# A change to a kernel

A Trainium2 kernel in raw Bass. Each change is traced through the code before it is run; then its result is given, and at the end why.

## The inputs

From the reference program:

~~~python
D_MODEL = 2048
BATCH = 1
SEQ = 256
DEPTH = 2
D_MIX = D_MODEL
GROUP = D_MIX // 4
MLA_HEADS = 4
MLA_NOPE = 128
MLA_ROPE = 64
MLA_V = GROUP // MLA_HEADS
MLA_QK = MLA_NOPE + MLA_ROPE
Q_LORA = 512
KV_LORA = 256
ROPE_BASE = 10000.0
ATT_BLOCK = 128
SC_WIDTH = GROUP
SC_K = 3
CF_WIDTH = GROUP
CF_K = 31
RET_HEADS = 4
RET_DV = GROUP // RET_HEADS
RET_DK = RET_DV // 2
RET_CHUNK = 128
D_FF = 5632
FFN_K = 3
PLE_DIM = 256
EPS = 1e-6
IN_SIZES = (Q_LORA, KV_LORA, MLA_ROPE,
            SC_WIDTH, SC_WIDTH, SC_WIDTH,
            CF_WIDTH, CF_WIDTH,
            RET_HEADS * RET_DK, RET_HEADS * RET_DK,
            RET_HEADS * RET_DV, RET_HEADS * RET_DV)
N_IN = sum(IN_SIZES)
F32 = jnp.float32
D_MIX_2 = D_MODEL
N_GROUPS = 4
GROUP_W = D_MIX_2 // N_GROUPS
HEAD_DIM = 128
N_HEADS = GROUP_W // HEAD_DIM
DIFF_QK_DIM = HEAD_DIM // 2
MOBA_BLOCK = 256
MOBA_TOPK = 3
MOBA_Q_CHUNK = 64
GLA_DK = HEAD_DIM // 2
GLA_DV = HEAD_DIM
GLA_RANK = 16
GLA_TAU = 16.0
Q_BLOCK = 128
def setup_inputs(seed=0):
    out = dict(first_inputs(seed))
    for name, value in second_inputs(seed + 1).items():
        if name != "x":
            out[name + "_2"] = value
    return out
def setup_inputs(seed=0):
    import zlib
    import numpy as np
    out = dict(_drawn_inputs(seed))
    spreads = {}
    factors = {'g_qa': 8.0,
     'g_kva': 8.0,
     'g_qn': 8.0,
     'g_kn': 8.0,
     'g_cf_ln': 5.729,
     'b_cf_ln': 6.252,
     'g_ret': 6.941,
     'g_ffn': 2.857,
     'g_pe': 8.0,
     'norm_g_2': 4.63,
     'fox_fb_2': 64.0,
     'diff_lam_2': 6.033,
     'diff_norm_g_2': 8.0,
     'gla_ba_2': 5.877,
     'gla_norm_g_2': 8.0,
     'final_norm_g_2': 7.635}
    for name, (base, spread) in spreads.items():
        noise = np.random.default_rng([zlib.crc32(name.encode()), seed]).standard_normal(out[name].shape)
        drawn = base * np.exp(spread * noise) if base else spread * noise
        out[name] = jnp.asarray(drawn.astype(out[name].dtype))
    for name, factor in factors.items():
        out[name] = (out[name] * factor).astype(out[name].dtype)
    return out
~~~

## The kernel

This version passes the check below. Parts that the changes do not touch are left out, as marked.

~~~python
from contextlib import ExitStack
import numpy as np
import concourse.bass as bass
from concourse import mybir
F32 = mybir.dt.float32
F32R = mybir.dt.float32r
I32 = mybir.dt.int32
ALU = mybir.AluOpType
ACT = mybir.ActivationFunctionType
AX = mybir.AxisListType.X
P = 128
T = 256
GROUP = 512
D = 2048
DC = D // P
L = 2
# ... lines 17 to 24 left out
RAW = 4
# ... lines 26 to 34 left out
    for base in range(0, P, group):
# ... lines 36 to 43 left out
    for base in range(0, P, group):
# ... lines 45 to 119 left out
    def add(key, name, l, kt, m, count, cols, k0=0):
# ... lines 121 to 152 left out
    return key[0] in ("zq", "zkr", "cfg", "cfa", "wo", "up", "down", "pg", "wout", "gla", "misc", "fox", "diff", "moba", "gates")
# ... lines 154 to 160 left out
def slabs_of(w, kt, m, cols, k0):
    if cols == [None]:
        w, cols = misc_columns(w), [0]
    if isinstance(cols[0], list):
        w, cols = np.concatenate([w[:, c:c + n] for c, n in cols[0]], 1), [0]
    rows = w[k0 * P:(k0 + kt) * P].reshape(kt, P, -1)
    return np.stack([rows[:, :, c:c + m].transpose(1, 0, 2).reshape(P, kt * m) for c in cols])
class Run:
    def __init__(self, slabs, kt, m, count, src, loop, first):
        self.slabs, self.kt, self.m, self.count, self.src, self.loop = slabs, kt, m, count, src, loop
        self.first = first
# ... lines 172 to 176 left out
def _build(nc, d, out, ctx):
    def sb(name, shape, dt=F32):
        return ctx.enter_context(nc.sbuf_tensor(name, shape, dt))
    x = sb("x", [P, DC, T])
    H = sb("H", [P, DC, 2 * T], F32R)
    area_raw = nc.sbuf_tensor("raw", [P, RAW, 2048], F32)
    raw = area_raw.__enter__()
    area_raw.__exit__(None, None, None)
    wlo = sb("wlo", [P, RAW, 2048], F32R)
    whi = sb("whi", [P, RAW, 2048], F32R)
# ... lines 187 to 192 left out
    g_qk = sb("g_qk", [P, L])
    trig = sb("trig", [P, 4, T])
    neglam = sb("neglam", [P, L])
    lamv = sb("lamv", [P, 8])
    wa2 = trig[0:16, 0:L, :]
    pT_hl = sb("pT_hl", [P, L, 2, 2 * T], F32R)
# ... lines 199 to 219 left out
    area_cq = nc.sbuf_tensor("cq", [P, 6, 2 * T], F32R)
    cq = area_cq.__enter__()
    area_cq.__exit__(None, None, None)
    area.__exit__(None, None, None)
    G = ctx.enter_context(nc.sbuf_tensor("G", [P, 2, GC, 2 * T], F32R))
    ctx.enter_context(nc.sbuf_tensor("rest_of_y", [P, 48 * T - 2 * GC * 2 * T], F32))
    bank = [ctx.enter_context(nc.psum_tensor(f"bank{b}", [P, 512], F32)) for b in range(4)]
    pS = ctx.enter_context(nc.psum_tensor("pS", [P, 512], F32))
    pT = ctx.enter_context(nc.psum_tensor("pT", [P, 512], F32))
    pO = ctx.enter_context(nc.psum_tensor("pO", [P, 512], F32))
    pX = ctx.enter_context(nc.psum_tensor("pX", [P, 512], F32))
    aux = [pS, pT, pO, pX]
    sems = {}
    def S(name):
        if name not in sems:
            sems[name] = ctx.enter_context(nc.semaphore(name))
        return sems[name]
    def C(name, a=0, b=None):
        at, w = CONST_AT[name]
        return cst[:, at + a:at + (w if b is None else b)]
# ... lines 240 to 243 left out
    HANDED = ("wo", "pg", "wout", "rg", "gates")
    runs, by, h_free = [], {}, {}
    sources = {"qn": cq, "qr": cq, "kv": cq[:, 4:6, :]}
    for key, _, _, kt, m, count, _, _ in slab_table():
        src = sources.get(key[0], H)
        if key[0] == "down":
            src = G[:, key[2] % 2]
        elif key[0] == "pe":
# ... lines 252 to 258 stand in the diff
        if key[0] in HANDED:
            h_free[key] = 3 * len(h_free)
        runs.append(by[key])
    def run_of(n):
        for r in runs:
            if r.first <= n < r.first + r.count:
                return r
        return None
    def groups(eng, r, tail):
        full = (r.count - max(tail, r.tail)) // 4 if r.loop else 0
# ... lines 269 to 276 left out
        for k in range(4 * full, r.count):
            yield k // 4, k % 4
    def at_run(r, i, j, ahead=0):
        return run_of(r.first + 4 * i + j + ahead) if isinstance(i, int) else r
    Y_ORDER = [list(range(DC)),
               [0, 1, 2, 3, 4, 5, 6, 7, 8, 9, 12, 13, 14, 15, 10, 11]]
    FIRST = (("zq", 0), ("zkr", 6), ("cfg", 7), ("cfa", 11), ("kv", 15), ("qn", 16), ("qr", 17), ("ret", 18),
             ("sc", 26), ("rg", 38))
    STAGES = [key for key, _ in FIRST]
    product = y[:, 12:12 + TAP_RING, :]
    MIXED = (("gla", 0), ("misc", 8), ("fox", 9), ("diff", 21), ("moba", 33), ("gates", 45))
    CHUNK = {"gla": 0, "fox": 8, "diff": 20, "moba": 0, "gates": 12}
# ... lines 289 to 291 left out
    fox_at = slice(32, 32 + 2 * HEADS)
    fox_f, fox_ln, fox_cum = sqacc[fox_at, :], sqtmp[fox_at, :], rstd[fox_at, :]
    fox_keys = z[fox_at, 0:HEADS, :]
    SWAP_8 = list(range(8, 16)) + list(range(8)) + list(range(16, 32))
    SWAP_16 = list(range(16, 32)) + list(range(16))
    def following(l):
        return ("g_mix", 1) if l == 0 else ("norm_g_2", 0)
    def advance(beside, stages=2):
        for _ in range(stages if beside is not None else 0):
            next(beside, None)
    def finish(beside):
        for _ in beside:
# ... lines 304 to 306 left out
    def _(sp):
# ... lines 308 to 311 left out
        for r in runs:
            for i, j in groups(sp, r, 0):
                n = r.first + j
                slot = n % RAW
                if not (isinstance(i, int) and n + 4 * i < RAW):
                    sp.wait_ge(S("slab_done"), n + 4 * i - RAW + 1)
                if isinstance(i, int) and n + 4 * i == 0:
                    continue
                src = r.slabs[bass.ds(4 * i + j, 1)].rearrange("a p w -> p (a w)")
                sp.dma_start(raw[:, slot, 0:r.kt * r.m], src).then_inc(S(f"raw{slot}"), 16)
# ... lines 322 to 327 left out
    def _(pool):
# ... lines 329 to 335 left out
        def square_sum(final, chunks=DC):
# ... lines 337 to 342 left out
            for c in range(chunks):
# ... lines 344 to 349 left out
                if c:
                    pool.wait_ge(S("pool_sq"), done["sq"])
                    ins = pool.tensor_tensor(sqacc[:], sqacc[:], sqtmp[:], ALU.add)
                    if c < chunks - 1:
# ... lines 354 to 359 left out
        def activations(l, g):
            r = by["up", l, g]
            base = (l * NG + g) * GC
            pool.wait_ge(S("square_sum"), done["norm"])
            for i, j in groups(pool, r, 2):
                if j % 2 == 0:
                    continue
# ... lines 367 to 373 left out
                pool.tensor_tensor(gg[:, T:2 * T], act_f[:], gg[:, 0:T].bitcast(F32),
                                   ALU.subtract).then_inc(S("g_ready"), 1)
        for l in range(L):
# ... lines 377 to 388 left out
            square_sum(slab_of(("wo", l)))
# ... lines 390 to 394 left out
        for l in range(L):
# ... lines 396 to 414 left out
    @block.tensor
    def _(pe):
        cnt = {}
# ... lines 418 to 426 stand in the diff
                    pe.wait_ge(S("evac"), n + 4 * i - 3)
                if free is not None:
                    free(j)
                b = bank[n % 4]
                for at in range(r.kt):
                    k = at if order is None else order[at]
                    if at == r.kt * 6 // 8:
                        advance(beside, 1)
                    if base is not None and at == r.kt // 2:
                        (within_first if key[0] in STAGES else within_slab)(key[1], base + 4 * i + j)
                    if operand is not None and j == 0 and (i == 0 if isinstance(i, int) else r.loop):
                        operand(k)
                    w = slice(k * r.m, (k + 1) * r.m)
                    if streams_both(key):
                        pe.matmul(b[0:r.m, :], whi[:, n % RAW, w], r.src[:, k, :], start=at == 0, stop=False)
                    else:
                        pe.matmul(b[0:r.m, 0:T], whi[:, n % RAW, w], r.src[:, k, 0:T], start=at == 0, stop=False)
                        pe.matmul(b[0:r.m, 0:T], whi[:, n % RAW, w], r.src[:, k, T:2 * T], start=False, stop=False)
                    last = pe.matmul(b[0:r.m, 0:T], wlo[:, n % RAW, w], r.src[:, k, 0:T], start=False,
                                     stop=at == r.kt - 1)
                    if key[0] in HANDED and isinstance(i, int) and 4 * i + j == r.count - 1 and at in (3, 7, 11):
                        last.then_inc(S("h_free"), 1)
                last.then_inc(S("slab_done"), 1)
                advance(beside, 1)
                if base is not None:
                    (behind_first if key[0] in STAGES else after_slab)(key[1], base + 4 * i + j)
        def both_units(l):
            r = by["pe", l]
            for u in range(2):
                n = r.first + u
# ... lines 457 to 464 stand in the diff
                            w = slice(8 * P * k + P * (2 * p + o), 8 * P * k + P * (2 * p + o + 1))
                            pe.matmul(dst, whi[:, n % RAW, w], r.src[:, k, 0:T], start=k == 0, stop=False,
                                      skip_group_check=True)
                            pe.matmul(dst, whi[:, n % RAW, w], r.src[:, k, T:2 * T], start=False, stop=False,
                                      skip_group_check=True)
                            last = pe.matmul(dst, wlo[:, n % RAW, w], r.src[:, k, 0:T], start=False, stop=k == 1,
                                             skip_group_check=True)
                    last.then_inc(S("slab_done" if p == 3 else "pe_out"), 1)
        def norm_sum():
            k = nth("norm")
            if k == 1:
                pe.wait_ge(S("x_squares"), 3)
# ... lines 477 to 482 left out
        def norm_beside(late=0):
            for _ in range(1 + late):
                yield
            norm_sum()
            yield
        def gate_norm(l):
            yield
            pe.wait_ge(S("evac"), by["pe", l].first + 2)
            norm_sum()
            yield
        def h_ready(base):
            return lambda c: pe.wait_ge(S("h_ready"), base + c + 1)
        def y_ready(base, block_):
            return lambda c: pe.wait_ge(S("h_ready"), base + Y_ORDER[block_].index(c) + 1)
        def pair_unit(key, banks, free):
# ... lines 498 to 500 left out
            pe.wait_ge(S("lo_ready"), n + 1)
            for p in range(outs // 2):
                pe.wait_ge(*free[p])
                b = bank[banks[p]]
                for o in range(2):
                    dst = b[:, o * T:(o + 1) * T]
                    for k in range(r.kt):
                        w = slice(r.m * k + P * (2 * p + o), r.m * k + P * (2 * p + o + 1))
                        pe.matmul(dst, whi[:, n % RAW, w], r.src[:, k, 0:T], start=k == 0, stop=False,
                                  skip_group_check=True)
                        pe.matmul(dst, whi[:, n % RAW, w], r.src[:, k, T:2 * T], start=False, stop=False,
                                  skip_group_check=True)
                        last = pe.matmul(dst, wlo[:, n % RAW, w], r.src[:, k, 0:T], start=False, stop=k == r.kt - 1,
                                         skip_group_check=True)
                last.then_inc(S("slab_done" if 2 * p + 2 == outs else "unit_out"), 1)
        def lora_sums(l):
            pe.wait_ge(S("lora_sq"), l + 1)
            for first, count, src in ((0, 4, w4[:, 0:4, :]), (2, 2, z[:, 12:14, :])):
                for t in range(2):
                    for c in range(count):
                        last = pe.matmul(pX[:, first + t:first + t + 1], src[:, c, t * P:(t + 1) * P], ones[:, 0:1],
                                         start=c == 0, stop=c == count - 1, skip_group_check=True)
            last.then_inc(S("lora_sums"), 1)
        def spread(places):
            pe.wait_ge(S("inverted"), nth("spread"))
            for dst, c in places:
                last = pe.matmul(dst, inv_rms[:, c:c + 1].to_broadcast([P, P]), C("ident"),
                                 start=True, stop=True, skip_group_check=True)
            last.then_inc(S("spread"), 1)
        def key_sums(l):
            pe.wait_ge(S("key_sq"), l + 1)
            for t in range(2):
                tok = slice(t * P, (t + 1) * P)
                pe.matmul(pX[:, 4 * t:4 * t + 4], z[0:64, 6, tok], ones[0:64, 0:4], start=True, stop=False,
                          skip_group_check=True)
                for h in range(HEADS):
                    last = pe.matmul(pX[:, 4 * t + h:4 * t + h + 1], w4[:, h, tok], ones[:, 0:1], start=False,
                                     stop=True, skip_group_check=True)
            last.then_inc(S("key_sums"), 1)
        def query_sums(l):
            pe.wait_ge(S("query_sq"), 2 * (l + 1))
            for t in range(2):
                tok = slice(t * P, (t + 1) * P)
                for p in range(2):
                    pe.matmul(pT[:, 4 * t + 2 * p:4 * t + 2 * p + 2], rstd[:, p * T + t * P:p * T + (t + 1) * P],
                              C("halves"), start=True, stop=False, skip_group_check=True)
                    for h in (2 * p, 2 * p + 1):
                        last = pe.matmul(pT[:, 4 * t + h:4 * t + h + 1], w4[:, h, tok], ones[:, 0:1], start=False,
                                         stop=True, skip_group_check=True)
            last.then_inc(S("query_sums"), 1)
        def turn_halves(lhs, srcs, to):
            for o, src in enumerate(srcs):
                last = pe.matmul(to[:, o * T:(o + 1) * T], lhs, src, start=True, stop=True, skip_group_check=True)
# ... lines 554 to 567 left out
        def ret_scores(l, h):
# ... lines 569 to 574 left out
            pe.matmul(pT[:, T:384], rk[:, P:T], rq[:, P:T], start=False, stop=True,
                      skip_group_check=True).then_inc(S("ret_scores"), 1)
# ... lines 577 to 622 left out
        def gla_levels(l, c, i):
# ... lines 624 to 631 left out
            for v in (2 * i, 2 * i + 1, 8)[0:3 if i == 3 else 2]:
                half = (LEVELS + (0,))[v]
                for e in range(2):
# ... lines 635 to 638 left out
                    if half >= 32:
                        for s in range(0, T, 2 * half):
                            kk, row = s // P, s % P
                            c0 = s + half if kk == 0 else T + s + half - P
                            last = pe.matmul(coarse[row:row + half, c0:c0 + half], ke[:, s:s + half],
                                             qe[:, s + half:s + 2 * half], start=False, stop=True,
                                             skip_group_check=True)
# ... lines 646 to 653 left out
        def gla_weighted(l, c):
            pe.wait_ge(S("gla_soft"), 2 * (2 * l + c + 1))
            pe.wait_ge(S("gla_mid"), 2 * l + c + 1)
            for e in range(2):
# ... lines 658 to 661 left out
                last = pe.matmul(right[:, 384:512], v[:, P:T], p[:, T:384], start=False, stop=True,
                                 skip_group_check=True)
# ... lines 664 to 684 left out
        def behind_first(l, s):
# ... lines 686 to 757 left out
        def after_slab(l, s):
            if s == 8:
                pe.wait_ge(S("evac"), by["gla", l].first + 8)
# ... lines 761 to 784 left out
            if 30 <= s < 38:
                h, u = (s - 30) // 2, s % 2
                pe.wait_ge(S("rope_pair"), 8 * l + (2 if h < 2 else 4))
                half = slice(64 * u, 64 * u + 64)
# ... lines 789 to 808 left out
            if 45 <= s < 49:
                h = s - 45
                scores([(z[:, h, :], z[:, 4 + h, :])], (S("rope_pair"), 8 * l + 8))
# ... lines 812 to 818 stand in the diff
            pe.wait_ge(S("cq_ready"), l + 1)
            pair_unit(("kv", l), [(n + p) % 4 for p in range(4)], [(S("evac"), n - 3 + p) for p in range(4)])
            pair_unit(("qn", l), [n % 4, (n + 1) % 4], [(S("unit_taken"), 4 * l + 1 + p) for p in range(2)])
            behind_first(l, 16)
            pair_unit(("qr", l), [(n + 2) % 4], [(S("unit_taken"), 4 * l + 3)])
            behind_first(l, 17)
            run(("ret", l), None, None, 18, free=lambda j, l=l, n=n: pe.wait_ge(
                *((S("unit_taken"), 4 * l + 4) if j else (S("evac"), n + 1))))
# ... lines 827 to 846 stand in the diff
            run(("wout", l), y_ready(hbase, 1), order=Y_ORDER[1])
            hbase += DC
        pe.wait_ge(S("square_sum"), nth("norm") - 1)
        for t in range(2):
            pe.matmul((pS, pT)[t][:, 0:1], sqacc[:, t * P:(t + 1) * P], ones[:, 0:1], start=True, stop=False,
                      skip_group_check=True)
        pe.wait_ge(S("last_square"), 1)
        for t in range(2):
            last = pe.matmul((pS, pT)[t][:, 0:1], w4[:, 0, t * P:(t + 1) * P], ones[:, 0:1], start=False, stop=True,
                             skip_group_check=True)
        last.then_inc(S("last_sums"), 1)
        pe.wait_ge(S("last_inverse"), 1)
        for t in range(2):
            last = pe.matmul(pX[:, t * P:(t + 1) * P], inv_rms[:, t:t + 1].to_broadcast([P, P]), C("ident"),
                             start=True, stop=True, skip_group_check=True)
        last.then_inc(S("last_spread"), 1)
    @block.scalar
    def _(act):
# ... lines 865 to 872 left out
        def split_hi(r, i, j, ahead):
            rr = at_run(r, i, j, ahead)
            if rr is None:
                return
            n = r.first + j + ahead
            if ahead and isinstance(i, int) and n + 4 * i == AHEAD:
                return
            w = rr.kt * rr.m
            act.wait_ge(S(f"raw{n % RAW}"), 16 * (n // RAW + 1 + i))
            act.activation(whi[:, n % RAW, 0:w], raw[:, n % RAW, 0:w], ACT.Copy).then_inc(S("hi_ready"), 1)
        def run(key, beside=None, base=None, last=None):
            r = by[key]
            for i, j in groups(act, r, AHEAD):
                if not (isinstance(i, int) and r.first + j + 4 * i == 0):
                    act.wait_ge(S("slab_done"), r.first + j + 4 * i)
                handing = last is not None and isinstance(i, int) and 4 * i + j == r.count - 1
                if handing:
                    last(0, 12)
                    yield i, j
                    last(12, DC)
                split_hi(r, i, j, AHEAD)
                if handing:
                    continue
                if base is not None:
                    (beside_first if key[0] in STAGES else beside_slab)(key[1], base + 4 * i + j)
                yield i, j
                advance(beside)
            act.wait_ge(S("slab_done"), r.first + r.count)
        def root(dst, src, mean):
            act.activation(dst, src, ACT.Sqrt, scale=mean, bias=eps[:]).then_inc(S("root"), 1)
# ... lines 903 to 905 left out
        def h_hi(src, name, base):
            for c in range(DC):
                if name:
                    act.wait_ge(S(name), base + c + 1)
                act.activation(H[:, c, 0:T], src(c), ACT.Copy).then_inc(S("h_hi"), 1)
        def x_hi(g, l, name, base, lo=0, hi=DC, handed=None):
            for c in range(lo, hi):
                if handed is not None:
                    r = by[handed]
                    act.wait_ge(*((S("h_free"), h_free[handed] + c // 4 + 1) if c < (10 if handed[0] == "wout" else 12)
                                  else (S("slab_done"), r.first + r.count)))
                act.wait_ge(*((S(f"x_in{c // 4}"), 16) if name == "x_in" else (S(name), base + c + 1)))
                act.activation(H[:, c, 0:T], x[:, c, :], ACT.Copy, scale=col(g, l, c)).then_inc(S("h_hi"), 1)
# ... lines 919 to 926 left out
        def take_values(chunk, frm):
            act.wait_ge(S("values_turned"), nth("values"))
            act.activation(z[:, chunk:chunk + 2, :].rearrange("p a t -> p (a t)"), frm[:], ACT.Copy).then_inc(S("values"), 1)
        def take_head_probs():
            act.wait_ge(S("probs_turned"), nth("take"))
            act.wait_ge(S("head_pv"), nth("v") - 1)
            act.activation(probT[:], pT[:, 0:384], ACT.Copy).then_inc(S("probT"), 1)
        def take_o(dst):
            act.wait_ge(S("head_pv"), cnt["v"])
            act.activation(dst, pO[:, 0:T], ACT.Copy).then_inc(S("o_taken"), 1)
        def squares(dst, src, name, wait):
            act.wait_ge(*wait)
            act.activation(dst, src, ACT.Square).then_inc(S(name), 1)
        def beside_first(l, s):
# ... lines 941 to 944 left out
            if s == 5:
                squares(w4[:], z[:, 0:4, :], "lora_part", (S("evac"), by["zq", l].first + 6))
# ... lines 947 to 957 left out
            if s == 8:
                act.wait_ge(S("lora_f32"), l + 1)
                act.activation(cq[:, :, 0:T], z[:, 0:6, :], ACT.Copy).then_inc(S("cq_hi"), 1)
# ... lines 961 to 992 left out
            if s == 37:
                squares(z[:, 16:20, :], z[:, 24:28, :], "cf_sq", (S("cf_centred"), 4 * (l + 1)))
            if s == 38:
                act.wait_ge(S("cf_sums"), l + 1)
                act.activation(inv_rms[:, 0:2], pX[:, 0:2], ACT.Sqrt, scale=1.0 / 512, bias=eps[:]).then_inc(S("root"), 1)
            if s == 40:
                for c in range(4):
                    act.wait_ge(S("cf_scaled"), 4 * l + c + 1)
                    act.activation(y[:, 8 + c, :], z[:, 24 + c, :], ACT.Silu,
                                   bias=col("b_cf_ln", l, c)).then_inc(S("cf_y"), 1)
            if 38 <= s:
                act.wait_ge(S("evac"), by["rg", l].first + s - 37)
                act.activation(z[:, 12 + s - 38, :], z[:, 12 + s - 38, :], ACT.Silu).then_inc(S("silu"), 1)
            if s == 40:
                act.wait_ge(S("evac"), by["sc", l].first + 12)
                act.wait_ge(S("cf_y"), 4 * (l + 1))
                for c in range(12):
                    act.wait_ge(S("h_free"), h_free["rg", l] + c // 4 + 1)
                    act.activation(H[:, c, 0:T], y[:, c, :], ACT.Copy).then_inc(S("h_hi"), 1)
            if s == 41:
                for c in range(12, 16):
                    act.wait_ge(S("ret_gated"), 4 * l + c - 11)
                    act.wait_ge(S("slab_done"), by["rg", l].first + 4)
                    act.activation(H[:, c, 0:T], y[:, c, :], ACT.Copy).then_inc(S("h_hi"), 1)
            if 13 <= s < 29:
                advance(tapping[-1], 4 if s < 28 else 100)
        def tap_products(l):
            for c in POOL_CF:
# ... lines 1021 to 1025 left out
                for s in range(1, 31):
# ... lines 1027 to 1029 left out
                    act.activation(product[:, n % TAP_RING, s:T], u[:, 0:T - s], ACT.Copy,
                                   scale=col("w_cf", l, (30 - s) * 4 + c)).then_inc(S("cf_product"), 1)
                    yield
        def set_up():
            act.wait_ge(S("angles"), 4)
# ... lines 1035 to 1043 stand in the diff
            act.wait_ge(S("evac"), r.first)
            for p in range(pairs):
                act.wait_ge(S("unit_out"), 4 * key[1] + (p if key[0] == "kv" else 3) + 1)
                b = bank[(by["kv", key[1]].first + p) % 4]
                act.activation(z[:, chunk + 2 * p:chunk + 2 * p + 2, :].rearrange("p a t -> p (a t)"), b[:],
                               ACT.Copy).then_inc(S("unit_taken"), 1)
# ... lines 1050 to 1062 left out
        def gla_mid(pair):
# ... lines 1064 to 1066 left out
            for e in range(2):
                last = act.activation(soft[:, e, P:T], (pS, pT)[e][:, P:T], ACT.Copy, scale=0.125)
            last.then_inc(S("gla_mid"), 1)
        def gla_take(l, c):
            act.wait_ge(S("gla_pv"), 2 * l + c + 1)
            for e in range(2):
                left, right = ((pS, pT), (pX, pO))[e]
                act.activation(y[:, 12 + 2 * c + e, 0:P], left[:, 384:512], ACT.Copy)
                last = act.activation(y[:, 12 + 2 * c + e, P:T], right[:, 384:512], ACT.Copy)
# ... lines 1076 to 1082 left out
        def silu(l, first, count, done):
            act.wait_ge(S("evac"), by["gates", l].first + done)
            act.activation(z[:, first:first + count, :], z[:, first:first + count, :],
# ... lines 1086 to 1136 left out
        def y_split(l, k):
            act.wait_ge(S("y_gated"), 16 * l + (k + 5 if k < 10 else k - 9 if k < 14 else k + 1))
            c = Y_ORDER[1][k]
            act.activation(H[:, c, 0:T], y[:, c, :], ACT.Copy).then_inc(S("h_hi"), 1)
        def scaled_outputs(lo, hi):
            for c in range(lo, hi):
                act.wait_ge(S("evac"), by["wout", L - 1].first + c + 1)
                if c == DC - 1:
                    act.activation(w4[:, 0, :], x[:, c, :], ACT.Square).then_inc(S("last_square"), 1)
                act.activation(z[:, c, :], x[:, c, :], ACT.Copy,
                               scale=col("final_norm_g_2", 0, c)).then_inc(S("scaled_x"), 1)
        act.dma_start(cols[:], d["cols"]).then_inc(S("cols_in"), 16)
        r0 = runs[0]
# ... lines 1150 to 1165 stand in the diff
                if key == "kv":
                    unit(("kv", l), 3, 8)
                if key == "qn":
                    unit(("qn", l), 1, 0)
                for _ in run((key, l), None, base):
                    pass
            for _ in run(("wo", l), last=lambda lo, hi, l=l: x_hi("g_ffn", l, "evac", by["wo", l].first, lo, hi, ("wo", l))):
                pass
            for g in range(NG + 1):
                if g < NG:
                    base = (l * NG + g) * GC
                    for i, j in run(("up", l, g)):
                        pair = base + 2 * i + j // 2
                        if g == 0 and isinstance(i, int) and i == 0 and j == 0:
                            norm()
                        if j % 2 == 0:
                            act.wait_ge(S("evac"), by["up", l, g].first + 4 * i + j + 1)
                            act.activation(tmp[:, 2, :], tmp[:, 1, :], ACT.Silu).then_inc(S("gate_silu"), 1)
                        else:
                            act.wait_ge(S("act_f32"), 1 + pair + 1)
                            act.activation(G[:, g % 2, bass.ds(2 * i + j // 2, 1), 0:T].rearrange("p a t -> p (a t)"),
                                           act_f[:], ACT.Copy).then_inc(S("g_hi"), 1)
                if g:
                    def handing(lo, hi, l=l):
                        x_hi("g_pe", l, "evac", by["down", l, NG - 1].first, lo, hi)
                    for _ in run(("down", l, g - 1), last=handing if g == NG else None):
                        pass
# ... lines 1193 to 1199 stand in the diff
                if isinstance(i, int) and i == 0 and j == 0:
                    norm()
                act.wait_ge(S("evac"), by["pg", l].first + 4 * i + j + 1)
                act.activation(tmp[:, 1, :], tmp[:, 0, :], ACT.Sigmoid).then_inc(S("pe_gate"), 1)
            norm()
        act.wait_ge(S("probT"), 8 * L)
# ... lines 1206 to 1208 left out
        for l in range(L):
            for key, base in MIXED:
                for _ in run((key, l), None, base):
# ... lines 1212 to 1214 left out
            handing = scaled_outputs
            if l == 0:
                def handing(lo, hi):
                    x_hi("norm_g_2", 1, "evac", by["wout", 0].first, lo, hi, ("wout", 0))
            for _ in run(("wout", l), last=handing):
# ... lines 1220 to 1227 left out
    def _(dve):
# ... lines 1229 to 1236 left out
        def split_lo(r, i, j, ahead):
            rr = at_run(r, i, j, ahead)
            if rr is None:
                return
            n = r.first + j + ahead
            if ahead and isinstance(i, int) and n + 4 * i == AHEAD:
                return
            w = rr.kt * rr.m
            dve.wait_ge(S("hi_ready"), n + 4 * i + 1)
            dve.tensor_tensor(wlo[:, n % RAW, 0:w], raw[:, n % RAW, 0:w], whi[:, n % RAW, 0:w].bitcast(F32),
                              ALU.subtract).then_inc(S("lo_ready"), 1)
# ... lines 1248 to 1260 stand in the diff
                if base is not None:
                    (after_first if key[0] in STAGES else after_split)(key[1], base + 4 * i + j)
                advance(beside)
        def folded(dst, b, m=P):
            return dve.tensor_reduce(dst, b[0:m, :].rearrange("p (h t) -> p t h", h=2), AX, ALU.add)
        def to_z(key, chunk, m=P, scaled=True, beside=None, base=None, taps=None):
            for i, j, b in run(key, beside, base):
                advance(taps, 0 if 4 * i + j == 0 else 2)
# ... lines 1269 to 1271 left out
                    dve.tensor_tensor(o, o, rms[0:m, :], ALU.mult).then_inc(S("evac"), 1)
                elif scaled:
                    dve.tensor_tensor(o, b[0:m, 0:T], rms[0:m, :], ALU.mult).then_inc(S("evac"), 1)
                else:
                    dve.tensor_copy(o, b[0:m, 0:T]).then_inc(S("evac"), 1)
# ... lines 1277 to 1285 left out
        def x_lo(g, l, lo=0, hi=DC):
            h0 = DC * ((cnt["h"] if lo else nth("h")) - 1)
            for c in range(lo, hi):
                dve.wait_ge(S("h_hi"), h0 + c + 1)
                dve.scalar_tensor_tensor(H[:, c, T:2 * T], x[:, c, :], col(g, l, c), H[:, c, 0:T].bitcast(F32),
                                         ALU.mult, ALU.subtract).then_inc(S("h_ready"), 1)
        def scaled(dst, b, m=P):
            return dve.tensor_tensor(dst, b[0:m, 0:T], rms[0:m, :], ALU.mult)
        def y_lo(block_, lo, hi):
            for k in range(lo, hi):
                c = Y_ORDER[block_][k]
                dve.wait_ge(S("h_hi"), DC * cnt["h"] + k + 1)
                dve.tensor_tensor(H[:, c, T:2 * T], y[:, c, :], H[:, c, 0:T].bitcast(F32),
                                  ALU.subtract).then_inc(S("h_ready"), 1)
        def residual(key, last=None):
            for i, j, b in run(key, last=last):
                xc = x[:, bass.ds(4 * i + j, 1), :].rearrange("p a t -> p (a t)")
                link_in_loop(dve.tensor_tensor(xc, xc, b[:, 0:T], ALU.add), i, j)
                dve.tensor_tensor(xc, xc, b[:, T:2 * T], ALU.add).then_inc(S("evac"), 1)
# ... lines 1305 to 1309 left out
        def loops_end(r, per=1):
            cnt["looplink"] = cnt.get("looplink", 0) + r.count * per
# ... lines 1312 to 1319 left out
        def probs(lam=None, unit=0):
            if lam is None:
# ... lines 1322 to 1368 left out
        def lora_low(l):
            dve.wait_ge(S("cq_hi"), l + 1)
            dve.tensor_tensor(cq[:, :, T:2 * T], z[:, 0:6, :], cq[:, :, 0:T].bitcast(F32),
                              ALU.subtract).then_inc(S("cq_ready"), 1)
# ... lines 1373 to 1376 left out
        def key_rope(l):
            dve.wait_ge(S("rotated"), nth("rot"))
            dve.wait_ge(S("trig"), 1)
            dve.scalar_tensor_tensor(small2[:], small[:], col("g_kn", l, 1), trig[:, 0, :], ALU.mult, ALU.mult)
            link(dve.tensor_tensor(tmp[:, 1, :], pO[:, 0:T], trig[:, 1, :], ALU.mult))
            link(dve.tensor_tensor(small2[:], small2[:], tmp[:, 1, :], ALU.add), "key_rope")
        def keys_scaled(l):
            dve.wait_ge(S("spread"), nth("spread"))
            dve.wait_ge(S("g_qk"), l + 1)
            for p, px in enumerate((pX, pO)):
# ... lines 1387 to 1389 left out
                for e in range(2):
                    half = slice(64 * e, 64 * e + 64)
                    ins = dve.tensor_tensor(z[half, 6 + p, :], small2[half, :], px[half, e * T:(e + 1) * T], ALU.mult)
            ins.then_inc(S("keys_scaled"), 1)
        def query_turned(l):
# ... lines 1395 to 1397 left out
            cos, sin = (trig[:, a, :].rearrange("p (a t) -> p a t", a=1).to_broadcast([P, 2, T]) for a in range(2))
# ... lines 1399 to 1427 left out
            dve.tensor_tensor(y[:, 12 + h, :], y[:, 12 + h, :], z[:, 12 + h, :], ALU.mult).then_inc(S("ret_gated"), 1)
        def after_first(l, s):
            if l == 0 and 2 <= s < 12:
# ... lines 1431 to 1439 stand in the diff
            if s == 7:
                lora_scaled(l)
            if s == 8:
# ... lines 1443 to 1455 left out
            if s in (23, 24):
                first = 16 + 2 * (s - 23)
                rope_two(z[:, first:first + 2, :], trig[:, 2, :], trig[:, 3, :], pX)
# ... lines 1459 to 1484 left out
        def decay_logs(l):
            dve.wait_ge(S("fox_ln"), l + 1)
            dve.wait_ge(S("decay_ln"), l + 1)
            dve.scalar_tensor_tensor(fox_f, fox_f, 0.0, fox_ln, ALU.min, ALU.subtract).then_inc(S("fox_log"), 1)
            for c in range(2):
                link(dve.scalar_tensor_tensor(tmp[:, c, :], tmp[:, c, :], 0.0, w4[:, c, :], ALU.min, ALU.subtract))
# ... lines 1491 to 1508 left out
        def level_diffs(c, i, n):
            if n:
                dve.wait_ge(S("level_ready"), n)
            for u in range(2):
# ... lines 1513 to 1515 left out
                ins = dve.tensor_tensor(decays[:, u, :].rearrange("p (n w) -> p n w", w=2 * half), cum, ref, ALU.subtract)
# ... lines 1517 to 1552 left out
        def gated(l, first, gate, count, scale=1.0):
# ... lines 1554 to 1617 left out
        def setup():
# ... lines 1619 to 1626 left out
            for g in range(2):
                link(dve.tensor_scalar(tmp[:, 2, :], z[:, 23, :], inv[:, g:g + 1], None, ALU.mult))
                for s, shift in ((0, 0.25), (1, 0.0)):
                    a, nn, r = tmp[:, 2, :], tmp[:, 3, :], trig[:, 2 * g + s, :]
                    link(dve.tensor_scalar(nn, a, 1.0 / (2 * PI), shift, ALU.mult, ALU.add))
                    link(dve.tensor_scalar(nn, nn, magic, None, ALU.add))
                    link(dve.tensor_scalar(nn, nn, magic, None, ALU.subtract))
# ... lines 1634 to 1641 left out
            for l in range(L):
# ... lines 1643 to 1645 left out
            yield
        def setup_end():
            dve.wait_ge(S("lam_exp"), 1)
            for l in range(L):
# ... lines 1650 to 1661 stand in the diff
        dve.wait_ge(S("cols_in"), 16)
        x_lo("g_mix", 0)
        split_lo(r0, 0, 1, 0)
        split_lo(r0, 0, 2, 0)
        for a, b, n in ((0, 4, 2), (8, 12, 4), (0, 8, 0)):
# ... lines 1667 to 1672 stand in the diff
                if key == "zq":
                    to_z((key, l), 0, base=base)
                else:
                    for i, j, b in run((key, l), None, base):
                        link(folded(small[:], b))
                        dve.tensor_tensor(small[:], small[:], rms[:], ALU.mult).then_inc(S("evac"), 1)
            to_z(("cfg", l), 8, base=7)
            taps = cf_taps(l)
            for i, j, b in run(("cfa", l), None, 11):
                c = 4 * i + j
                dve.wait_ge(S("cf_gate"), 4 * l + c + 1)
                link(folded(z[:, 28 + c, :], b))
# ... lines 1685 to 1691 stand in the diff
                    dve.tensor_copy(z[:, chunk:chunk + 2, :].rearrange("p a t -> p (a t)"),
                                    bank[at % 4][:]).then_inc(S("evac"), 1)
                    advance(taps, 3)
            to_z(("ret", l), 16, base=18, taps=taps)
            for i, j, b in run(("sc", l), None, 26):
# ... lines 1697 to 1703 stand in the diff
                    c = k - 8
                    link(scaled(tmp[:, 3, :], b))
                    u, o = z[:, 8 + c, :], tmp[:, 2, :]
                    link(dve.tensor_tensor(u, u, tmp[:, 3, :], ALU.mult))
# ... lines 1708 to 1711 left out
                    dve.tensor_tensor(y[:, 4 + c, :], y[:, 4 + c, :], o, ALU.mult).then_inc(S("evac"), 1)
            to_z(("rg", l), 12, base=38)
            nth("h")
            residual(("wo", l), lambda lo, hi, l=l: x_lo("g_ffn", l, lo, hi))
            for g in range(NG + 1):
                if g < NG:
                    base = (l * NG + g) * GC
                    wc = col_at["w_ffn_conv", l] + g * GC
                    for i, j, b in run(("up", l, g)):
# ... lines 1721 to 1726 left out
                        dve.wait_ge(S("evac"), by["up", l, g].first + 4 * i + j)
                        if g == 0 and isinstance(i, int) and i == 0 and j == 0:
# ... lines 1729 to 1735 left out
                                                 ALU.mult, ALU.add).then_inc(S("evac"), 1)
                    loops_end(by["up", l, g], 4)
                if g:
# ... lines 1739 to 1745 stand in the diff
                k = 4 * i + j
                if isinstance(i, int) and i == 0 and j == 0:
                    inverse()
                link_in_loop(folded(tmp[:, 0, :], b), i, j, 2, 0)
                dve.tensor_tensor(tmp[:, 0, :], tmp[:, 0, :], rms[:], ALU.mult).then_inc(S("evac"), 1)
# ... lines 1751 to 1755 left out
            loops_end(by["pg", l], 2)
            inverse()
        for l in range(L):
            for key, base in MIXED:
                if key == "misc":
                    for i, j, b in run((key, l), None, base):
                        link(folded(small[0:64, :], b, 64))
                        dve.tensor_tensor(small[0:64, :], small[0:64, :], rms[0:64, :], ALU.mult).then_inc(S("evac"), 1)
# ... lines 1764 to 1777 left out
def kernel(**inputs):
# ... lines 1779 to 1782 left out
    slabs = {slab_name(key): slabs_of(inputs[name][l], kt, m, cols, k0)
             for key, name, l, kt, m, count, cols, k0 in slab_table()}
    laid = {"const": np.concatenate(list(CONST.values()), 1), "tables": TABLES, "cols": packed_vectors(inputs),
            "x": inputs["x"][0].reshape(T, DC, P).transpose(2, 1, 0).reshape(P, DC * T),
            "p": inputs["p"][:, 0].reshape(L, T, 2, P).transpose(3, 0, 2, 1).reshape(P, L * 2 * T),
# ... lines 1788 to 1796 left out
~~~

## The check

Each version is built for the chip and then run in the instruction-level simulator with its race detector on. The run must end, and the outputs must be finite and agree with the reference within bounds. A version can fail by a data race, a semaphore race, a deadlock, NaN or inf, wrong values, a read of memory that it has not written, or a refusal by the build. The simulator fills memory that was never written with NaN and refuses most reads of bytes that still belong to an earlier tile.

## Change 1, to the kernel above

~~~diff
--- before.py
+++ after.py
@@ -252,7 +252,7 @@
             src = pT_hl[:, key[1]]
         loop = key[0] in ("wo", "up", "down", "pg", "wout")
         by[key] = Run(d[slab_name(key)], kt, m, count, src, loop, sum(r.count for r in runs))
-        if key[0] == "pg" or key[0] == "up" and key[2] == 0:
+        if key[0] in ("pg", "wo") or key[0] == "up" and key[2] == 0:
             by[key].head = 1
         if key[0] in HANDED[:3] or key[0] == "down" and key[2] == NG - 1:
             by[key].tail = 4
@@ -418,9 +418,44 @@
         def nth(name):
             cnt[name] = cnt.get(name, 0) + 1
             return cnt[name]
-        def run(key, operand=None, beside=None, base=None, free=None, order=None):
+        def high_first(key, h_base, order):
             r = by[key]
+            rank = list(range(r.kt)) if order is None else [order.index(c) for c in range(r.kt)]
+            chunks = list(range(r.kt)) if order is None else order
+            for u in range(2):
+                n = r.first + u
+                pe.wait_ge(S("lo_ready"), n + 1)
+                if n >= 4:
+                    pe.wait_ge(S("evac"), n - 3)
+                b = bank[n % 4]
+                for k in chunks:
+                    if u == 0:
+                        pe.wait_ge(S("h_hi"), h_base + rank[k] + 1)
+                    w = slice(k * r.m, (k + 1) * r.m)
+                    pe.matmul(b[:, 0:T], whi[:, n % RAW, w], r.src[:, k, 0:T], start=k == chunks[0], stop=False,
+                              skip_group_check=True)
+                    pe.matmul(b[:, 0:T], wlo[:, n % RAW, w], r.src[:, k, 0:T], start=False, stop=k == chunks[-1],
+                              skip_group_check=True)
+            for u in range(2):
+                n = r.first + u
+                b = bank[n % 4]
+                for k in chunks:
+                    if u == 0:
+                        pe.wait_ge(S("h_ready"), h_base + rank[k] + 1)
+                    last = pe.matmul(b[:, T:2 * T], whi[:, n % RAW, k * r.m:(k + 1) * r.m], r.src[:, k, T:2 * T],
+                                     start=k == chunks[0], stop=k == chunks[-1], skip_group_check=True)
+                last.then_inc(S("slab_done"), 1)
+        def run(key, operand=None, beside=None, base=None, free=None, order=None, high=None):
+            r = by[key]
+            if high is not None:
+                high_first(key, high, order)
+                advance(beside, 4)
+                if base is not None:
+                    for u in range(2):
+                        (behind_first if key[0] in STAGES else after_slab)(key[1], base + u)
             for i, j in groups(pe, r, 0):
+                if high is not None and isinstance(i, int) and 4 * i + j < 2:
+                    continue
                 n = r.first + j
                 pe.wait_ge(S("lo_ready"), n + 4 * i + 1)
                 if not (isinstance(i, int) and n + 4 * i < 4):
@@ -457,8 +492,8 @@
                 pe.wait_ge(S("lo_ready"), n + 1)
                 for p in range(4):
                     if u == 0:
-                        pe.wait_ge(S("evac"), r.first - 1 + min(p, 1))
-                    b = aux[p] if u else bank[(r.first + 2 + p) % 4]
+                        pe.wait_ge(S("evac"), r.first - 3 + p)
+                    b = aux[p] if u else bank[(r.first + p) % 4]
                     for o in range(2):
                         dst = b[:, o * T:(o + 1) * T]
                         for k in range(2):
@@ -812,7 +847,7 @@
         pe.wait_ge(S("pool_const"), 4)
         hbase = 0
         for l in range(L):
-            run(("zq", l), h_ready(hbase), None, 0)
+            run(("zq", l), h_ready(hbase), None, 0, high=hbase if l else None)
             for key, base in FIRST[1:4]:
                 run((key, l), None, None, base)
             n = by["kv", l].first
@@ -827,20 +862,21 @@
             for key, base in FIRST[8:]:
                 run((key, l), None, None, base)
             hbase += DC
-            run(("wo", l), y_ready(hbase, 0), order=Y_ORDER[0])
+            run(("wo", l), y_ready(hbase, 0), order=Y_ORDER[0], high=hbase)
             hbase += DC
             for g in range(NG + 1):
                 if g < NG:
-                    run(("up", l, g), h_ready(hbase) if g == 0 else None, norm_beside() if g == 0 else None)
+                    run(("up", l, g), None, norm_beside() if g == 0 else None, high=hbase if g == 0 else None)
                 if g:
                     run(("down", l, g - 1), lambda c, g=g: pe.wait_ge(S("g_ready"), 1 + (l * NG + g) * GC))
             hbase += DC
             pe.wait_ge(S("p_ready"), 4)
             both_units(l)
-            run(("pg", l), h_ready(hbase), gate_norm(l), free=lambda j, l=l: pe.wait_ge(S("pe_taken"), 6 * l + 1 + min(j, 2)))
+            run(("pg", l), h_ready(hbase), gate_norm(l), free=lambda j, l=l: pe.wait_ge(
+                *((S("pe_taken"), 6 * l + 3) if j != 1 else (S("evac"), by["pe", l].first + 1))))
             hbase += DC
         for l in range(L):
-            run(("gla", l), h_ready(hbase), norm_beside(), 0)
+            run(("gla", l), None, norm_beside(), 0, high=hbase)
             for key, base in MIXED[1:]:
                 run((key, l), None, None, base)
             hbase += DC
@@ -1035,9 +1071,6 @@
             act.activation(trig[:], trig[:], ACT.Sin).then_inc(S("trig"), 1)
             act.wait_ge(S("lam_sums"), 4)
             act.activation(lamv[:, 4:8], lamv[:, 0:4], ACT.Exp).then_inc(S("lam_exp"), 1)
-            act.wait_ge(S("p_in"), 16)
-            act.activation(pT_hl[:, :, :, 0:T], z[:, 16:20, :].rearrange("p (l c) t -> p l c t", l=L),
-                           ACT.Copy).then_inc(S("p_hi"), 1)
         def unit(key, pairs, chunk):
             r = by[key]
             act.wait_ge(S("slab_done"), r.first)
@@ -1150,16 +1183,19 @@
         split_hi(r0, 0, 0, 0)
         act.wait_ge(S("cols_in"), 16)
         x_hi("g_mix", 0, "x_in", 0)
+        act.dma_start(z[:, 16:20, :].rearrange("p a t -> p (a t)"), d["p"]).then_inc(S("p_in"), 16)
         act.dma_start(cst[:], d["const"]).then_inc(S("const_in"), 16)
         act.dma_start(z[:, 20:22, :].rearrange("p l t -> p (l t)"),
                       d["diff_lam_2"].rearrange("l a e -> (l a e)").partition_broadcast(P)).then_inc(S("small_in"), 16)
         act.dma_start(z[:, 22, :].bitcast(I32), d["positions"][0].partition_broadcast(P)).then_inc(S("small_in"), 16)
-        act.dma_start(z[:, 16:20, :].rearrange("p a t -> p (a t)"), d["p"]).then_inc(S("p_in"), 16)
         split_hi(r0, 0, 1, 0)
         split_hi(r0, 0, 2, 0)
         for k in range(4):
             act.activation(y[:, 4 * k:4 * k + 4, :], x[:, 4 * k:4 * k + 4, :], ACT.Square).then_inc(S("x_square"), 1)
         split_hi(r0, 0, 3, 0)
+        act.wait_ge(S("p_in"), 16)
+        act.activation(pT_hl[:, :, :, 0:T], z[:, 16:20, :].rearrange("p (l c) t -> p l c t", l=L),
+                       ACT.Copy).then_inc(S("p_hi"), 1)
         norm()
         for l in range(L):
             for key, base in FIRST:
@@ -1193,7 +1229,7 @@
             for _, u in run(("pe", l)):
                 for p in range(3):
                     act.wait_ge(S("pe_out"), 6 * l + 3 * u + p + 1)
-                    b = aux[p] if u else bank[(by["pe", l].first + 2 + p) % 4]
+                    b = aux[p] if u else bank[(by["pe", l].first + p) % 4]
                     act.activation(z[:, 8 * u + 2 * p:8 * u + 2 * p + 2, :].rearrange("p a t -> p (a t)"), b[:],
                                    ACT.Copy).then_inc(S("pe_taken"), 1)
             for i, j in run(("pg", l), last=lambda lo, hi, l=l: x_hi(*following(l), "gated", DC * l, lo, hi, ("pg", l))):
@@ -1248,13 +1284,10 @@
         def run(key, beside=None, base=None, last=None):
             r = by[key]
             for i, j in groups(dve, r, AHEAD):
-                handing = last is not None and isinstance(i, int) and 4 * i + j == r.count - 1
-                if handing:
-                    last(0, 12)
                 dve.wait_ge(S("slab_done"), r.first + j + 4 * i + 1)
                 yield i, j, bank[(r.first + j) % 4]
-                if handing:
-                    last(12, DC)
+                if last is not None and isinstance(i, int) and 4 * i + j == r.count - 1:
+                    last(0, DC)
                 if base is not None:
                     (before_first if key[0] in STAGES else before_split)(key[1], base + 4 * i + j)
                 split_lo(r, i, j, AHEAD)
@@ -1431,9 +1464,9 @@
                 advance(setting, 1)
             if l == 0 and s == 11:
                 finish(setting)
-            if l == 0 and s == 13:
+            if l == 0 and s == 31:
                 setup_end()
-            if s == 13:
+            if s == 15:
                 key_rope(l)
             if s == 6:
                 invert(4)
@@ -1650,12 +1683,6 @@
                 li = 0.8 - 0.6 * float(np.exp(-0.3 * l))
                 link(dve.tensor_scalar(neglam[:, l:l + 1], lamv[:, 5 + 2 * l:6 + 2 * l], lamv[:, 4 + 2 * l:5 + 2 * l],
                                        -li, ALU.subtract, ALU.add))
-            dve.wait_ge(S("p_hi"), 1)
-            for k in range(4):
-                hl = pT_hl[:, k // 2, k % 2, :]
-                dve.tensor_tensor(hl[:, T:2 * T], z[:, 16 + k, :], hl[:, 0:T].bitcast(F32),
-                                  ALU.subtract).then_inc(S("p_ready"), 1)
-            dve.wait_ge(S("trig"), 1)
         setting = setup()
         r0 = runs[0]
         split_lo(r0, 0, 0, 0)
@@ -1667,6 +1694,12 @@
             dve.wait_ge(*((S("x_square"), n) if n else (S("x_squares"), 2)))
             dve.tensor_tensor(y[:, a:a + 4, :], y[:, a:a + 4, :], y[:, b:b + 4, :], ALU.add).then_inc(S("x_squares"), 1)
         split_lo(r0, 0, 3, 0)
+        advance(setting, 2)
+        dve.wait_ge(S("p_hi"), 1)
+        for k in range(4):
+            hl = pT_hl[:, k // 2, k % 2, :]
+            dve.tensor_tensor(hl[:, T:2 * T], z[:, 16 + k, :], hl[:, 0:T].bitcast(F32),
+                              ALU.subtract).then_inc(S("p_ready"), 1)
         inverse()
         for l in range(L):
             for key, base in FIRST[:2]:
@@ -1685,7 +1718,7 @@
                 link(dve.tensor_tensor(z[:, 28 + c, :], z[:, 28 + c, :], rms[:], ALU.mult))
                 dve.tensor_tensor(z[:, 28 + c, :], z[:, 28 + c, :], z[:, 8 + c, :], ALU.mult).then_inc(S("evac"), 1)
                 if c:
-                    advance(taps, 5)
+                    advance(taps, 5 if c == 1 else 3)
             n = by["kv", l].first
             for key, base, at, chunk in (("kv", 15, n + 3, 14), ("qn", 16, n + 1, 2), ("qr", 17, n + 2, 4)):
                 for _ in run((key, l), None, base):
@@ -1697,7 +1730,7 @@
                 k = 4 * i + j
                 if k == 8:
                     finish(taps)
-                advance(taps, 3)
+                advance(taps, 4)
                 if k < 8:
                     scaled(y[:, 4 + k, :] if k < 4 else z[:, 4 + k, :], b).then_inc(S("evac"), 1)
                 else:
@@ -1739,7 +1772,7 @@
                     residual(("down", l, g - 1),
                              (lambda lo, hi, l=l: x_lo("g_pe", l, lo, hi)) if g == NG else None)
             for i, j, _ in run(("pe", l)):
-                b = pX if j else bank[(by["pe", l].first + 5) % 4]
+                b = pX if j else bank[(by["pe", l].first + 3) % 4]
                 dve.tensor_copy(z[:, 8 * j + 6:8 * j + 8, :].rearrange("p a t -> p (a t)"), b[:]).then_inc(S("evac"), 1)
             dve.wait_ge(S("pe_taken"), 6 * (l + 1))
             for i, j, b in run(("pg", l), last=lambda lo, hi, l=l: x_lo(*following(l), lo, hi)):
~~~

### Trace

1. Hunks in order.
- `wo` gets `head = 1`, so its first group of four slabs is unrolled.
- PE gains `high_first` and a `high` argument. It touches banks n%4, whi, wlo, H, and waits on `h_hi`, `h_ready`, `evac`, `lo_ready`.
- `both_units` moves its first unit to banks (first+p)%4 with waits `evac` first-3+p.
- `zq` (l=1), `wo`, `up` g=0 and `gla` use `high`; `pg` gets a new `free`.
- ACT moves the p DMA and `p_hi` early and reads the shifted unit banks.
- DVE calls `last(0, DC)` after the last slab; `key_rope` goes from s=13 to 15 and `setup_end` from 13 to 31, without the p and `trig` parts.
- `p_ready` work moves before `inverse()`, with `advance(setting, 2)`; tap rates change; the DVE unit bank becomes first+3.

2. Is the PSUM arithmetic of `high_first` right? In pass one, bank n%4 gets columns 0:256, starting at the first chunk. All 16 chunks add whi·hi and wlo·hi. Pass two writes 256:512 with `start=k == chunks[0]`. The Trainium skill says that a start clears written-bits over the whole bank, but not data. Columns 0:256 receive no further matmul, so their sum survives, and 256:512 overwrites once and then adds. The printed consumers combine the halves through `folded` or two adds in `residual`. The terms equal those of `run`: hi·hi, lo·hi and hi·lo. The four keys all satisfy `streams_both` (`zq`, `wo`, `up`, `gla`).

3. Are banks free? For u=0 `evac` ≥ n-3 means slab n-4 is out; for u=1 n is one larger, with the same formula. `slab_done` for u=0 is raised after its own second pass, and DVE reads only then. PE meanwhile writes the other bank. No collision.

4. Can the two-slab wait starve? ACT's `run` waits `slab_done` ≥ n and then splits n+AHEAD; the slot logic with RAW=4 and slabs 0 to 3 split beforehand fits AHEAD=3, though its line is left out. For `up`.first=n, slab n is split at `wo` trip 13 and n+1 at trip 14. Only n+2 waits for the final trip, where ACT runs `last(12, DC)` before `split_hi` and DVE runs `last(0, DC)` before `split_lo`. `high_first` needs n and n+1 only, so it never waits on n+2. A third slab would be tighter; two are safe.

5. Does the `last` move on DVE create a cycle? Old order: x_lo(0,12), slab, x_lo(12,16). New: slab, body (`evac`), x_lo(0,16). ACT's x_hi(12,16) needs `evac` of slab 16, which the body raises before x_lo. x_lo(0,16) waits `h_hi` h0+1..h0+16, with h0 = DC*(nth-1) since lo is 0; the old second call used `cnt`, so one increment per pass remains. For `pg`, ACT's yield body gives `pe_gate` before its last(12,16), and DVE's body comes before its x_lo. No cycle.

6. `h_hi` counts: each H fill adds 16 on ACT, and hbase grows by 16 at each: zq 0, wo 16, up 32, pg 48, zq(1) 64, gla(0) 128, wout 144. For `wo`, y chunks are counted in c order and Y_ORDER[0] is the identity, so rank equals c. Chunks 12 to 15 need `ret_gated` and `slab_done` rg.first+4. PE has finished `rg` by then. The `h_ready` pass repeats the same base. The unit u=1 relies on waits PE already passed.

7. H overwrites: ACT's x_hi waits `h_free` steps or `slab_done` of the handed run. `h_free` sits on the final slab, at 4i+j == 15, still in the ordinary loop. x_lo follows `h_hi`. Closed.

8. Skipped calls: the `high` branch of `run` calls `behind_first`/`after_slab` for s=0,1 but not `within_first`/`within_slab`. Could either hold the norm sum for `zq` at l=1? Their bodies are left out, so nothing can be concluded. For `gla` and `up`, `advance(beside, 4)` matches the two advances per slab, and `norm_beside` finishes within it. Its `square_sum` depends on evacuations of the previous run, not on the new slabs.

9. `head` on `wo`: the first group yields integer i, so the `continue` for 4i+j<2 is taken exactly in trips 0 and 1. `up` already has head for g=0, as `pg` does. The tail of 4 leaves loop trips in between. `operand` fires only at j=0, i=0, which is skipped; `high_first` holds the wait in its place.

10. Units of `pe`, first=f. p=0..3 use banks f..f+3; bank (f+p)%4 last held slab f-4+p, released by `evac` ≥ f-3+p. Matches. ACT reads p=0..2 from the same banks and DVE reads f+3 after `slab_done` f+1. The u=1 unit keeps `aux`. Then pg.first=f+2: j=0 takes p=2's bank, j=1 p=3's, j=2 p=0's, j=3 p=1's. j≠1 waits `pe_taken` 6l+3, which covers p=0..2 on in-order ACT; j=1 waits `evac` f+1, the DVE copy. A swapped index would collide here; the numbers agree.

11. Early p. ACT starts the DMA into z 16:20, waits `p_in`, writes the high halves and raises `p_hi`; DVE then subtracts and raises `p_ready` four times, once per chunk. PE's wait of 4 remains satisfiable. ret writes z 16 onward only at s=18. ACT's wait stands after its split of slab 3, which depends on nothing DVE does afterwards. `set_up` no longer needs p.

12. `advance(setting, 2)` uses tmp 2 and 3, trig and z 23 earlier. Its inputs are DMAs issued before; some setup lines are left out. The later `finish(setting)` at s=11 still completes it.

13. `trig` wait removed from `setup_end`: `key_rope` has its own `dve.wait_ge(S("trig"), 1)`, and ropes at s=23 follow on DVE. At s=15 `key_rope` runs after kv's `slab_done`. PE's kv unit needs `cq_ready` and `evac` only, so it does not await `key_rope` in the printed lines. `keys_scaled` uses small2 after `spread`. Whether PE reuses pO between s=13 and 15 lies in left-out lines. neglam is first needed for `diff`, far after s=31.

14. Taps: 5+3+3 in cfa, then 4 per sc slab; `finish(taps)` at k=8 still drains everything, and `advance` tolerates an exhausted generator. ACT's product ring waits are left out.

15. Weighing: no fault appears in the printed lines. The riskiest new access is the second-half start in a bank that already holds a finished first half, closed by the rule that start clears bits, not data, and by `slab_done` coming last. Residual doubt rests on the skipped within-slab hooks and the later pO read. The forecast is a pass.

Verdict before the run: it passes the check (chance of passing: 74 in 100).

### Result

The version passed the check. It also gave the right result on a Trainium2 chip.

## Why change 1 passed

A near version failed with a data race:

~~~text
RaceCondition: Single-core race (core 0)
WRITE(cq) without proper synchronization with prior op WRITE(y) that updates p_in to 16, but this WRITE only waited on p_in >= 0. The prior op is SDMA packets on HWDGE queue of Activation (qActDynamicHW) engines 0,1,2,3,4,5,6,7,8,9,10,11,12,13,14,15 (#4 on engine 0).
Prior Instruction I-19443 : ACT DMACopy wait:S[x_squares]>=3 out=[dt.float32@y_set+2048:[[4096, 128], [1, 1024]]] in=[dt.float32@in_p_set:[[1024, 128], [1, 1024]]] queue=qActDynamicHW mode=Copy oob_is_err=True cce_op=AluOpType.bypass single_packet=False ant_dge_precooked=True  update:S[p_in]+=16
[cut]
~~~

From that version to this one (the hunks that bear on the fault; 2 others are left out):

~~~diff
--- before.py
+++ after.py
@@ -1074,7 +1072,4 @@
             act.wait_ge(S("lam_sums"), 4)
             act.activation(lamv[:, 4:8], lamv[:, 0:4], ACT.Exp).then_inc(S("lam_exp"), 1)
-            act.wait_ge(S("p_in"), 16)
-            act.activation(pT_hl[:, :, :, 0:T], y[:, 8:12, :].rearrange("p (l c) t -> p l c t", l=L),
-                           ACT.Copy).then_inc(S("p_hi"), 1)
         def unit(key, pairs, chunk):
             r = by[key]
@@ -1189,4 +1184,5 @@
         act.wait_ge(S("cols_in"), 16)
         x_hi("g_mix", 0, "x_in", 0)
+        act.dma_start(z[:, 16:20, :].rearrange("p a t -> p (a t)"), d["p"]).then_inc(S("p_in"), 16)
         act.dma_start(cst[:], d["const"]).then_inc(S("const_in"), 16)
         act.dma_start(z[:, 20:22, :].rearrange("p l t -> p (l t)"),
@@ -1198,7 +1194,8 @@
             act.activation(y[:, 4 * k:4 * k + 4, :], x[:, 4 * k:4 * k + 4, :], ACT.Square).then_inc(S("x_square"), 1)
         split_hi(r0, 0, 3, 0)
+        act.wait_ge(S("p_in"), 16)
+        act.activation(pT_hl[:, :, :, 0:T], z[:, 16:20, :].rearrange("p (l c) t -> p l c t", l=L),
+                       ACT.Copy).then_inc(S("p_hi"), 1)
         norm()
-        act.wait_ge(S("x_squares"), 3)
-        act.dma_start(y[:, 8:12, :].rearrange("p a t -> p (a t)"), d["p"]).then_inc(S("p_in"), 16)
         for l in range(L):
             for key, base in FIRST:
@@ -1703,4 +1695,10 @@
             dve.tensor_tensor(y[:, a:a + 4, :], y[:, a:a + 4, :], y[:, b:b + 4, :], ALU.add).then_inc(S("x_squares"), 1)
         split_lo(r0, 0, 3, 0)
+        advance(setting, 2)
+        dve.wait_ge(S("p_hi"), 1)
+        for k in range(4):
+            hl = pT_hl[:, k // 2, k % 2, :]
+            dve.tensor_tensor(hl[:, T:2 * T], z[:, 16 + k, :], hl[:, 0:T].bitcast(F32),
+                              ALU.subtract).then_inc(S("p_ready"), 1)
         inverse()
         for l in range(L):
~~~

The place most easily broken is the moved load of `p`: a queue DMA lands at its own time, so whoever next writes its destination must be ordered behind `p_in`.

The near version loaded into `y[:, 8:12, :]`; its message gives that DMA as `y_set+2048`, waiting on `S[x_squares]>=3`. The bytes of `cq` overlap it, and the later WRITE(cq) "only waited on p_in >= 0". Its wait `act.wait_ge(S("p_in"), 16)` stood in `set_up`; the message shows that the cq write was not ordered behind it. The message is cut before the writing instruction, so `cq_hi` on ACT is likely, not named.

This version loads into `z[:, 16:20, :]` and ACT waits `p_in` 16 before `norm()` and before every run, then raises `p_hi`. DVE waits `p_hi` before subtracting, and the first printed later writer of z 16:20 is DVE's own `to_z(("ret", l), 16, ...)`. So every printed later write to cq or to z 16:20 comes behind the landing.

The rule is the DMA page's: only the full completion count means the data has landed. The message shows the checker applying it.

The bank arithmetic of `high_first` holds too: a start clears written-bits, not data (PSUM page).

The trace in hindsight. The forecast was right. Step 11 closes the load of `p`; step 15 ranks the PSUM start riskiest instead, though the near run failed at the load.

Step 9, "fires only at j=0, i=0": for a loop run it also fires at j=0 of each loop trip, since the condition is `r.loop` there. For `wo` that wait is already met.

Step 7, "waits `h_free` steps or `slab_done` of the handed run": the `g_pe` call passes no handed run and waits `evac` only.

Step 13, "needs `cq_ready` and `evac` only": `pair_unit` also waits `lo_ready`, which DVE's split raises three slabs earlier, so `key_rope` is still not awaited.

Recounts of steps 6, 10 and 14 agree.

Steps 8, 12, 13 and 14 leaned on left-out lines. The pass settles the skipped hooks and the pO read for the simulator; the chip run gave right values.

To carry over. When a DMA load is moved or given another destination, list every tensor that shares those bytes and find, for each next writer, the wait on the full completion count that precedes it.
